# A change to a kernel

A Trainium2 kernel in Tile for eight cores. Each change is traced through the code before it is run; then its result is given, and at the end why.

## The inputs

From the reference program:

~~~python
D_MODEL = 1024
BATCH = 1
SEQ = 1024
DEPTH = 2
N_META = 16
CONV_WIDTH = 4
NORM_EPS = 1e-6
RG_WIDTH = 2 * D_MODEL
RG_BLOCK = 256
RG_BLOCKS = RG_WIDTH // RG_BLOCK
RG_C = 8.0
DN_HEAD_DIM = 128
DN_QK_HEADS = D_MODEL // DN_HEAD_DIM
DN_V_HEADS = 2 * DN_QK_HEADS
DN_QK_WIDTH = DN_QK_HEADS * DN_HEAD_DIM
DN_V_WIDTH = DN_V_HEADS * DN_HEAD_DIM
DN_CONV_CH = 2 * DN_QK_WIDTH + DN_V_WIDTH
DN_PROJ = DN_CONV_CH + DN_V_WIDTH + 4 * DN_V_HEADS
CHUNK = 64
N_A_LAYERS = (DEPTH + 1) // 2
N_B_LAYERS = DEPTH // 2
kernel_name = "hybrid_rglru_gdn_meta_encoder"
_drawn_inputs = setup_float32
def setup_float32(seed: int = 0) -> dict:
    key = jax.random.key(0)
    ks = jax.random.split(key, 16)
    nrm = jax.random.normal
    f32 = jnp.float32
    a0 = jax.random.uniform(ks[8], (N_A_LAYERS, 2, RG_WIDTH), f32, 0.9, 0.999)
    dt = jax.random.uniform(ks[13], (N_B_LAYERS, 2, DN_V_HEADS), f32, 0.001, 0.1)
    return {
        "x": nrm(ks[0], (BATCH, SEQ, D_MODEL), f32),
        "meta_tokens": nrm(ks[1], (N_META, D_MODEL), f32),
        "norm_w": 1.0 + 0.1 * nrm(ks[2], (DEPTH, 2, D_MODEL), f32),
        "rg_w_in": nrm(ks[3], (N_A_LAYERS, D_MODEL, 2 * RG_WIDTH), f32) * D_MODEL ** -0.5,
        "rg_conv_w": nrm(ks[4], (N_A_LAYERS, CONV_WIDTH, RG_WIDTH), f32) * CONV_WIDTH ** -0.5,
        "rg_conv_b": 0.01 * nrm(ks[5], (N_A_LAYERS, RG_WIDTH), f32),
        "rg_gate_w": nrm(ks[6], (N_A_LAYERS, 2, 2, RG_BLOCKS, RG_BLOCK, RG_BLOCK), f32) * RG_BLOCK ** -0.5,
        "rg_gate_b": 0.1 * nrm(ks[7], (N_A_LAYERS, 2, 2, RG_BLOCKS, RG_BLOCK), f32),
        "rg_lambda": jnp.log(a0) - jnp.log1p(-a0),
        "rg_w_out": nrm(ks[9], (N_A_LAYERS, RG_WIDTH, D_MODEL), f32) * RG_WIDTH ** -0.5,
        "dn_w_in": nrm(ks[10], (N_B_LAYERS, D_MODEL, DN_PROJ), f32) * D_MODEL ** -0.5,
        "dn_conv_w": nrm(ks[11], (N_B_LAYERS, CONV_WIDTH, DN_CONV_CH), f32) * CONV_WIDTH ** -0.5,
        "dn_a_log": jnp.log(jax.random.uniform(ks[12], (N_B_LAYERS, 2, DN_V_HEADS), f32, 1.0, 16.0)),
        "dn_dt_bias": jnp.log(jnp.expm1(dt)),
        "dn_norm_w": 1.0 + 0.1 * nrm(ks[14], (N_B_LAYERS, DN_HEAD_DIM), f32),
        "dn_w_out": nrm(ks[15], (N_B_LAYERS, DN_V_WIDTH, D_MODEL), f32) * DN_V_WIDTH ** -0.5,
    }
def setup_float32(seed=0):
    import zlib
    import numpy as np
    out = dict(_drawn_inputs(seed))
    spreads = {}
    factors = {}
    for name, (base, spread) in spreads.items():
        noise = np.random.default_rng([zlib.crc32(name.encode()), seed]).standard_normal(out[name].shape)
        drawn = base * np.exp(spread * noise) if base else spread * noise
        out[name] = __import__('jax').numpy.asarray(drawn.astype(out[name].dtype))
    for name, factor in factors.items():
        out[name] = (out[name] * factor).astype(out[name].dtype)
    return out
def setup_inputs():
    return {k: jnp.asarray(v).astype(jnp.bfloat16) for k, v in setup_float32(0).items()}
~~~

## The kernel

This version passes the check below. Parts that the changes do not touch are left out, as marked.

~~~python
from concourse import mybir, bass
from concourse.kernels.custom_comms.mesh import tile_mesh_alltoall_device
BF = mybir.dt.bfloat16
F32 = mybir.dt.float32
A = mybir.AluOpType
AF = mybir.ActivationFunctionType
G8 = [list(range(8))]
R8 = ("core_a", "core_b", "hbm")
EPS = 1e-6
T = 1040
TOKCH = [(0, 400), (400, 384), (784, 256)]
def input_shard_spec():
    return {
        "rg_conv_w": (None, None, R8),
        "rg_conv_b": (None, R8),
        "rg_gate_w": (None, None, None, R8, None, None),
        "rg_gate_b": (None, None, None, R8, None),
        "rg_lambda": (None, None, R8),
        "dn_a_log": (None, None, R8),
        "dn_dt_bias": (None, None, R8),
    }
def bc(ap, n, axis):
    ap = ap.unsqueeze(axis)
    shape = list(ap.shape)
    shape[axis] = n
    return ap.broadcast_to(shape)
class Act:
    TABLED = (AF.Exp, AF.Ln, AF.Tanh, AF.Silu, AF.Sqrt)
    def __init__(self, tc):
        self.tc, self.s = tc, tc.nc.scalar
        self.seen, self.fence = [], None
        self.info = mybir.DependencyInfo(mybir.DependencyClass.NoSync, mybir.DependencyReason.DATA)
    def phase(self, name):
        f = self.s.preload_act_table_set(name)
        for i in self.seen + ([self.fence] if self.fence is not None else []):
            self.tc.add_manual_dep(f.ins, i.ins.name, self.info, reason="activation phase")
        self.seen, self.fence = [], f
    def activation(self, out, in_, func, **kw):
        i = self.s.activation(out, in_, func, **kw)
        if func in self.TABLED:
            if self.fence is not None:
                self.tc.add_manual_dep(i.ins, self.fence.ins.name, self.info, reason="activation phase")
            self.seen.append(i)
        return i
    def __getattr__(self, n):
        return getattr(self.s, n)
LNEXP, TANHEXP, SQRT, SILU = "natural_log_exp_and_others", "exp_and_others", "sqrt_and_others", "silu_and_others"
def kernel(tc, ins, outs):
    nc = tc.nc
    V, P, PE, SY = nc.vector, nc.gpsimd, nc.tensor, nc.sync
    S = Act(tc)
# ... lines 52 to 56 left out
    def exchange2(os_, is_, **pattern):
        with tc.collective(replica_groups=G8, shared_outs=os_, sems=2) as cc:
            inc = [cc.remote_dma_broadcast_einops(o, i, remote_sem=s_, **pattern) for o, i, s_ in zip(os_, is_, cc.sems)]
            for o, n, s_ in zip(os_, inc, cc.sems):
                cc.wait_inc(s_, n, acquire=[o])
    from contextlib import ExitStack
    es = ExitStack()
    with es:
        cst = es.enter_context(tc.sbuf_pool(name="cst", bufs=1))
        def ctile(shape, dt, name):
            return cst.tile(shape, dt, name=name)
# ... lines 68 to 80 left out
        def wtile(shape, dt, name):
            return pw_.tile(shape, dt, name=name)
# ... lines 83 to 88 left out
        wo1 = pwo.tile([128, 8, 2, 1024], BF, name="wo1")
        hT = pwo.tile([128, 8, 130], BF, name="hT")
        oA = [pwo.tile([128, 8, 130], BF, name=f"oA{c}") for c in range(2)]
        ot = [pwo.tile([128, 8, 130], BF, name=f"ot{c}") for c in range(2)]
# ... lines 93 to 95 left out
        w1 = pa.tile([128, 8, 512], BF, name="w1")
        gw = pa.tile([128, 2, 2, 2, 256], BF, name="gw")
        xo = pa.tile([128, 1024], BF, name="xo")
        mo = pa.tile([2, 1024], BF, name="mo")
        prow = pa.tile([54, 128], BF, name="prow")
        prow2 = pa.tile([17, 128], BF, name="prow2")
        xT = pa.tile([128, 8, T], BF, name="xT")
        xb = pa.tile([128, 2, T + 3], BF, name="xb")
        zs = pa.tile([128, 2, T], BF, name="zs")
        xc = pa.tile([128, 2, T], BF, name="xc")
        rsx = pa.tile([128, T], F32, name="rsx")
        px = esx.enter_context(tc.sbuf_pool(name="px", bufs=1))
        xin = [px.tile([128, 4, 1024], BF, name=f"xin{i}") for i in range(2)]
        xm = px.tile([16, 1024], BF, name="xm")
# ... lines 110 to 159 left out
        def sel(o, i, pat, base, cm, op=A.is_ge, fill=0.0):
            P.affine_select(out=o, in_=i, pattern=pat, compare_op=op, fill=fill, base=base, channel_multiplier=cm)
# ... lines 162 to 207 left out
        def mmA(name):
            return psA.tile([128, 512], F32, name=name, tag="mm", bufs=5)
        def col(i):
            return pc[:, i:i + 1]
        with tc.psum_pool(name="psT", bufs=1) as psT:
            def params():
                pT = psT.tile([128, 8, 128], BF, name="pT", tag="tp", bufs=3)
                PE.transpose(pT[:, 0, 0:54], prow[:], ident[0:54, 0:54])
                V.tensor_copy(pc[:, 0:54], pT[:, 0, 0:54])
            def fold(h):
                for k in range(8):
                    V.tensor_scalar(w1[:, k, 256 * h:256 * h + 256], w1[:, k, 256 * h:256 * h + 256], col(o_nw + k), None, A.mult)
            sqx = px.tile([128, 8, 400], BF, name="sqx")
            groups = ((0, 1, 2, 3), (4, 5, 6), (7, 8))
            for gi, (g0, gn) in enumerate(TOKCH):
                for t in groups[gi]:
# ... lines 224 to 227 left out
                    pT = psT.tile([128, 8, 128], BF, name="pT", tag="tp", bufs=3)
# ... lines 229 to 245 left out
            pT = psT.tile([128, 8, 128], BF, name="pT", tag="tp", bufs=3)
            PE.transpose(pT[:, 0, 0:17], prow2[:], ident[0:17, 0:17])
            V.tensor_copy(pc[:, 54:71], pT[:, 0, 0:17])
            pT = psT.tile([128, 8, 128], BF, name="pT", tag="tp", bufs=3)
# ... lines 250 to 252 left out
            pT = psT.tile([128, 8, 128], BF, name="pT", tag="tp", bufs=3)
# ... lines 254 to 258 left out
        with tc.sbuf_pool(name="sA", bufs=1, reuse_waits="tile") as sA, tc.sbuf_pool(name="wkA", bufs=2, reuse_waits="tile") as wkA:
            dgA = sA.tile([128, 2, 4, 128], BF, name="dgA")
# ... lines 261 to 263 left out
            hgb = sA.tile([128, 8], F32, name="hgb")
            V.tensor_scalar(hgb[:], pc[:, o_gb:o_gb + 8], 0.5, None, A.mult)
            lam = pc[:, o_lam:o_lam + 4]
            sp = sA.tile([128, 4, 4], F32, name="sp")
# ... lines 268 to 271 left out
            V.tensor_scalar(sp[:, 2, :], sp[:, 0, :], 0.0, None, A.max)
            V.tensor_tensor(sp[:, 3, :], sp[:, 1, :], sp[:, 2, :], A.add)
            csh = sA.tile([128, 4], F32, name="csh")
            cs1 = sA.tile([128, 4], F32, name="cs1")
# ... lines 276 to 278 left out
            P.memset(xb[:, :, T + 1:T + 3], 0.0)
            def proj(m, evac):
                for (t0, n) in TOKCH:
                    pp = mmA("pp")
                    for k in range(8):
                        PE.matmul(pp[:, 0:n], lhsT=w1[:, k, 128 * m:128 * m + 128], rhs=xT[:, k, t0:t0 + n], start=(k == 0), stop=(k == 7))
                    evac(pp, t0, n)
            for c in range(2):
                proj(c, lambda pp, t0, n: V.tensor_tensor(xb[:, c, 1 + t0:1 + t0 + n], pp[:, 0:n], rsx[:, t0:t0 + n], A.mult))
            for k in range(8):
                P.tensor_scalar(wB[:, k, 0:768], wB[:, k, 0:768], col(o_nw + 16 + k), None, A.mult)
            V.tensor_tensor(wab[:], wab[:], bc(pc[:, o_nw + 16:o_nw + 24], 8, 2), A.mult)
            S.phase(TANHEXP)
            for c in range(2):
                for (t0, n) in TOKCH:
# ... lines 294 to 298 left out
                    else:
                        V.tensor_scalar(xc[:, c, t0:t0 + n], pp[:, 0:n], col(o_cb + c), None, A.add)
            def zev(c):
                def f(pp, t0, n):
                    V.tensor_tensor(zs[:, c, t0:t0 + n], pp[:, 0:n], rsx[:, t0:t0 + n], A.mult)
                return f
            pend, hlast = {}, []
            def gates(c, d):
                tr = wkA.tile([128, T], F32, name="tr", tag="f32", bufs=6)
                ti = wkA.tile([128, T], BF, name="ti", bufs=4)
                for g, dst in ((0, tr), (1, ti)):
# ... lines 310 to 315 left out
                    if g == 0:
                        av = wkA.tile([128, T], F32, name="av", tag="f32", bufs=6)
                        a2 = wkA.tile([128, T], F32, name="a2", tag="f32", bufs=6)
# ... lines 319 to 321 left out
                        V.tensor_scalar(a2[:], a2[:], -1.0, None, A.max)
                V.tensor_scalar(ti[:], ti[:], 1.0, None, A.add)
                V.tensor_tensor(ti[:], ti[:], xc[:, c, :], A.mult)
                pend[c, d] = (av, a2, ti)
            def zproj(c):
                proj(2 + c, zev(c))
            def zgate(c):
                tz = wkA.tile([128, T], BF, name="tz", bufs=1)
                S.activation(tz[:], zs[:, c], AF.Tanh, scale=0.5)
                V.tensor_scalar(tz[:], tz[:], 1.0, None, A.add)
                V.tensor_tensor(zs[:, c], tz[:], zs[:, c], A.mult)
            def roots(c):
                for d in range(2):
                    av, a2, ti = pend[c, d]
                    sq = wkA.tile([128, T], BF, name="sq")
                    S.activation(sq[:], a2[:], AF.Sqrt, bias=one1[:])
                    V.tensor_tensor(ti[:], ti[:], sq[:], A.mult)
                    pend[c, d] = (av, ti)
            def scans(c):
                hh = []
                for d in range(2):
                    av, ti = pend[c, d]
                    h = wkA.tile([128, T], BF, name=f"h{d}")
                    if d == 0:
                        V.tensor_tensor_scan(h[:], av[:], ti[:], 0.0, A.mult, A.add)
                    else:
                        V.tensor_tensor_scan(h[:, ::-1], av[:, ::-1], ti[:, ::-1], 0.0, A.mult, A.add)
                    hh.append(h)
                hlast[:] = hh
                hs = wkA.tile([128, T], BF, name="hs", bufs=1)
                V.tensor_tensor(hs[:], hh[0][:], hh[1][:], A.add)
                V.tensor_tensor(oA[c][:, :, 0:2], hs[:, 0:16].rearrange("p (r t) -> p r t", t=2), zs[:, c, 0:16].rearrange("p (r t) -> p r t", t=2), A.mult)
                V.tensor_tensor(oA[c][:, :, 2:130], hs[:, 16:].rearrange("p (r t) -> p r t", t=128), zs[:, c, 16:].rearrange("p (r t) -> p r t", t=128), A.mult)
# ... lines 355 to 375 left out
        def warm(psum, rhs, n, behind=None):
            for _ in range(n):
                m = PE.matmul(psum, lhsT=ones[:], rhs=rhs, start=True, stop=True)
                if behind is not None:
                    tc.add_manual_dep(m.ins, behind.ins.name, S.info, reason="order")
        with tc.sbuf_pool(name="sM", bufs=1) as sM:
            pwm = mmA("pwm")
            h1 = sM.tile([128, 8, 130], F32, name="h1")
            py = [psM.tile([128, 512], F32, name=f"py{b}") for b in range(3)]
            def pyv(m):
                return py[m // 3][:, (m % 3) * 130:(m % 3) * 130 + 130]
            for c in range(2):
                if c == 1:
                    warm(pwm[:], hlast[0][:, 0:512], 18, behind)
                for m in range(8):
                    for r in range(8):
                        behind = PE.matmul(pyv(m), lhsT=wo1[:, r, c, 128 * m:128 * m + 128], rhs=ot[c][:, r, :], start=(c == 0 and r == 0 and m % 3 == 0), stop=(c == 1 and r == 7), skip_group_check=True)
            w1q = sM.tile([128, 8], F32, name="w1q")
            V.tensor_scalar(w1q[:], pc[:, o_nw + 8:o_nw + 16], 0.25, None, A.mult)
            grp = [(0, 3), (3, 3), (6, 2)]
            sqy = sM.tile([128, 8, 130], BF, name="sqy")
            yw = sM.tile([128, 8, 130], BF, name="yw")
# ... lines 398 to 404 left out
            rs = sM.tile([128, 2, 130], F32, name="rs")
            rsb = sM.tile([128, 130], BF, name="rsb")
            S.activation(rs[:, 0, :], pss[:, 0:130], AF.Ln, scale=1.0 / 1024, bias=epsb[:])
            S.activation(rsb[:], rs[:, 0, :], AF.Exp, scale=-0.5)
            sq1 = sM.tile([128, 8, 130], BF, name="sq1")
            pss2 = mmA("pss2")
            for q in range(2):
                k4 = slice(4 * q, 4 * q + 4)
                V.tensor_tensor(yw[:, k4], yw[:, k4], bc(rsb[:], 4, 1), A.mult)
                V.tensor_tensor(h1[:, k4], yw[:, k4], hT[:, k4], A.add)
                S.activation(sq1[:, k4], h1[:, k4], AF.Square)
                for m in range(4 * q, 4 * q + 4):
# ... lines 417 to 420 left out
            for q in range(2):
                k4 = slice(4 * q, 4 * q + 4)
                y2 = sM.tile([128, 4, 130], BF, name=f"y2_{q}")
# ... lines 424 to 442 left out
        R = {}
        ready = set()
        done = set()
        NPS = {"ps": 6, "pq": 2}
        def ps(name, tag="ps"):
            return psD.tile([128, 4, 128], F32, name=name, tag=tag, bufs=NPS[tag])
        def psl(name, tag="ps"):
            return psD.tile([128, 512], F32, name=name, tag=tag, bufs=NPS[tag])
        def tr(p, i, src, C):
            K = src.shape[0]
            PE.matmul(p[0:C, i, 0:K], lhsT=src, rhs=ident[0:K, 0:K], start=True, stop=True)
        def w(name, tag, bufs):
            return wD.tile([128, 4, 128], BF, name=name, tag=tag, bufs=bufs)
        cps = {}
        def cpt(c):
            if c not in cps:
                cps[c] = sB.tile([128, T + 3], BF, name="cp", bufs=2)
                V.memset(cps[c][:, 0:1], 0.0)
                V.memset(cps[c][:, T + 1:T + 3], 0.0)
            return cps[c]
        agm = sB.tile([128, 8, 8, 2], BF, name="agm")
# ... lines 464 to 466 left out
        def agk(k, r0, r1):
            return ag[k // 4][:, r0:r1, k % 4, 2:130]
        SEG = ((None, 0, 16), (0, 16, 512), (4, 528, 512))
        wcol = (128, 0, 256, 384, 512, 640)
        def bproj(c, si):
            r, t0, n = SEG[si]
            pp = psl("pp", "pq")
            for k in range(8):
                rhs = agm[:, k, :] if r is None else agk(k, r, r + 4)
                PE.matmul(pp[:, 0:n], lhsT=wB[:, k, wcol[c]:wcol[c] + 128], rhs=rhs, start=(k == 0), stop=(k == 7))
            if c >= 4:
                (S.copy if si == 1 else V.tensor_copy)(zb[:, c - 4, t0 - 16:t0 - 16 + n], pp[:, 0:n])
            elif c >= 2:
                V.tensor_copy(cpt(c)[:, 1 + t0:1 + t0 + n], pp[:, 0:n])
            else:
                S.copy(cpt(c)[:, 1 + t0:1 + t0 + n], pp[:, 0:n])
        def bconv(c, t0, n):
# ... lines 484 to 487 left out
            if c == 0:
                ek = sB.tile([128, 400], F32, name="ek", bufs=2)
# ... lines 490 to 497 left out
        def kproj(q):
            for si in range(3):
                r, t0, n = SEG[si]
                for k in range(4 * q, 4 * q + 4):
                    rhs = agm[:, k, :] if r is None else agk(k, r, r + 4)
                    PE.matmul(kpp[si][:, 0:n], lhsT=wB[:, k, 128:256], rhs=rhs, start=(k == 0), stop=(k == 7))
                if q == 1:
                    S.copy(cpt(0)[:, 1 + t0:1 + t0 + n], kpp[si][:, 0:n])
        pab = psl("pab")[:, 0:72].rearrange("p (t e) -> p t e", e=8)
        for q in range(2):
            for t in (1, 2, 3, 4, 5, 6, 7, 8, 0):
                n = 16 if t == 0 else 128
                for k in range(4 * q, 4 * q + 4):
                    lhs = agm[:, k, :] if t == 0 else ag[q][:, t - 1, k % 4, 2:130]
                    PE.matmul(pab[0:n, t, :], lhsT=lhs, rhs=wab[:, k, :], start=(t == 1 and k == 0), stop=(k == 7), skip_group_check=True)
            kproj(q)
        for (t0, n) in TOKCH:
            bconv(0, t0, n)
        ab = sB.tile([128, 9, 8], F32, name="ab")
# ... lines 517 to 519 left out
        sp = sB.tile([128, 4, 9, 4], F32, name="spB")
        V.tensor_tensor(sp[:, 0], ab[:, :, 0:4], bc(albf[:, 4:8], 9, 1), A.add)
        V.tensor_scalar(sp[:, 1], sp[:, 0], -1.0, None, A.mult)
        V.tensor_tensor(sp[:, 1], sp[:, 1], sp[:, 0], A.min)
        S.activation(sp[:, 1], sp[:, 1], AF.Exp)
        S.activation(sp[:, 1], sp[:, 1], AF.Ln, bias=one1[:])
        V.tensor_scalar(sp[:, 0], sp[:, 0], 0.0, None, A.max)
        V.tensor_tensor(sp[:, 0], sp[:, 0], sp[:, 1], A.add)
        ea = sB.tile([128, 4], F32, name="ea")
        S.activation(ea[:], albf[:, 0:4], AF.Exp)
# ... lines 530 to 536 left out
        V.tensor_scalar(sp[:, 2], sp[:, 2], 0.0, None, A.max)
        V.tensor_tensor(sp[:, 3], sp[:, 3], sp[:, 2], A.add)
        pg = psl("pg")[:, 0:180].rearrange("p (i e) -> p i e", e=36)
        ggf = gg[:].rearrange("p c d -> p (c d)")
# ... lines 541 to 543 left out
        sc = sB.tile([128, 2, 9, 4], F32, name="sc")
# ... lines 545 to 552 left out
        ic8 = sD.tile([128, 8], BF, name="ic8")
        V.tensor_reduce(ic8[:], ident[:].rearrange("p (n b) -> p b n", b=8), mybir.AxisListType.X, A.max)
        ic16 = sD.tile([128, 16], BF, name="ic16")
        V.tensor_reduce(ic16[:], ident[:].rearrange("p (n b) -> p b n", b=16), mybir.AxisListType.X, A.max)
        hmk = sD.tile([128, 3, 2], F32, name="hmk")
        for lv, b in ((0, 16), (1, 32), (2, 64)):
            V.tensor_reduce(hmk[:, lv, 0:1], bd[b // 2].rearrange("p (n b) -> p n b", b=b)[:, :, 0:b // 2], mybir.AxisListType.XY, A.max)
            V.tensor_scalar(hmk[:, lv, 1:2], hmk[:, lv, 0:1], -1.0, 1.0, A.mult, A.add)
        Yx = [sD.tile([128, 4, 128], BF, name=f"Yx{i}") for i in range(4)]
        for y in Yx:
            P.tensor_copy(y[:], bc(ident[:], 4, 1))
        Pz = sD.tile([16, 2, 16], BF, name="Pz")
        P.memset(Pz[:], 0.0)
        def geom(c):
            if c == 0:
                return 16, slice(0, 16), 1, 2
            return 128, slice(16 + 128 * (c - 1), 16 + 128 * c), 2, 4
        def dhb(t, C, c, nd):
            return bc(t[0:C, c, 0:nd], 128, 2)
        def l2norm(i):
            for (t0, n) in TOKCH:
                tt = slice(t0, t0 + n)
                sqk = sB.tile([128, 400], BF, name="sqk", bufs=2)
                rk = sB.tile([128, 400], BF, name="rk", bufs=2)
                ln = sB.tile([128, 400], F32, name="ln", bufs=2)
# ... lines 578 to 587 left out
        def decay(c):
# ... lines 589 to 591 left out
            Dt = sD.tile([128, 4, 128], BF, name=f"QK{c}")
            r["QK"] = Dt
            def gc_row(p, dh, **kw):
                PE.matmul(p[0:C, dh, 0:C], lhsT=bc(gg[0:C, c, dh], C, 1), rhs=um[0:C, dh // 2, 0:C], **kw)
            if c > 0:
# ... lines 597 to 599 left out
                qd = sD.tile([128, 4, 128], BF, name=f"qd{c}")
# ... lines 601 to 608 left out
        def front(c):
# ... lines 610 to 614 left out
            kk = wD.tile([128, 128], BF, name="kk", bufs=2)
            S.copy(kk[0:C, 0:C], pk[0:C, 0, 0:C])
            Pm = w("Pm", "Pm", 8) if c else wD.tile([16, 2, 16], BF, name="Pm0", bufs=1)
# ... lines 618 to 628 left out
            tokk = wD.tile([128, 128], BF, name="tokk", bufs=9)
            S.copy(tokk[0:C], pt[0:C, 0])
            r["tokk"] = tokk
            kt = sD.tile([128, 4, 128], BF, name=f"kt{c}")
            r["kt"] = kt
            r["PO"] = []
        def offdiag(c):
            r = R[c]
            for m in (mo16, mo32, mo64, mo128):
                PO = w("PO", "PO", 32)
                E = P if m is mo128 or m is mo64 else V
                E.tensor_tensor(PO[:], r["Pm"][:], bc(m[:], 4, 1), A.mult)
                r["PO"].append(PO)
            ke = r["ke"] = r["Pm"]
            P.tensor_tensor(ke[:], bc(r["tokk"][:], 4, 1), dhb(kes, 128, c, 4), A.mult)
        def ktail(c):
            C, tk, ndir, nd = geom(c)
            r = R[c]
            P.tensor_tensor(r["kt"][0:C, 0:nd, :], bc(r["tokk"][0:C, :], nd, 1), dhb(kts, C, c, nd), A.mult)
        def qside(c):
            C, tk, ndir, nd = geom(c)
            r = R[c]
            pk = ps("pk", "pq")
            PE.matmul(pk[:, 0, :], lhsT=kq[:, 0, tk], rhs=kq[:, 1, tk], start=True, stop=True)
            kqs = wD.tile([128, 128], BF, name="kqs", bufs=2)
            S.copy(kqs[:], pk[:, 0, :])
            V.tensor_tensor(r["QK"][:], r["QK"][:], bc(kqs[:], 4, 1), A.mult)
            P.tensor_tensor(r["qd"][:], r["qd"][:], bc(kq[:, 1, tk], 4, 1), A.mult)
        def vtok(c):
            C, tk, ndir, nd = geom(c)
            pt = ps("pt", "pq")
            for i in range(2):
                tr(pt, i, vv[:, i, tk], C)
            if c == 0:
                tokv = sD.tile([128, 2, 128], BF, name="tokv0")[:]
            else:
                tokv = vv[:, :, tk]
            S.copy(tokv[0:C], pt[0:C, 0:2])
            R.setdefault(c, {})["tokv"] = tokv
        def project(cs):
            for c in cs:
                for si in range(3):
                    if c >= 4 and si == 0:
                        continue
                    bproj(c, si)
                    yield
                if c < 4:
                    for (t0, n) in TOKCH:
                        bconv(c, t0, n)
                        yield
        def vstage():
            yield from project((1, 2, 3))
            S.phase(SILU)
            for h in range(2):
                S.activation(vv[:, h], vv[:, h], AF.Silu)
            S.activation(kq[:, 1], kq[:, 1], AF.Silu)
            ktail(0)
            yield
            for c in ALL:
                vtok(c)
                yield
# ... lines 690 to 693 left out
                wo2[r0 + r] = (v, r, n)
        def load_wo2():
            for r0, (v, r, n) in wo2.items():
                if r == 0:
                    SY.dma_start(out=v, in_=ins["dn_w_out"][0][256 * r0:256 * (r0 + n), :].rearrange("(r c p) n -> p r c n", p=128, c=2))
        def qstage():
            yield from project((4, 5))
            load_wo2()
            for h in range(2):
                S.activation(zb[:, h], zb[:, h], AF.Silu)
                V.tensor_scalar(zb[:, h], zb[:, h], col(o_dn), None, A.mult)
            S.phase(LNEXP)
            yield
            yield from l2norm(1)
            for c in (4, 5, 3, 6, 2, 7, 1, 8):
                while "Pm" not in R[c]:
                    yield
                qside(c)
                yield
        def prep0():
            uc = None
            for it in range(15):
                pu = psD.tile([128, 32, 16], F32, name="pu", tag="ps", bufs=6)
                for dh in range(2):
                    PE.matmul(pu[0:16, dh, :], lhsT=Pz[0:16, dh, 0:16], rhs=ic16[0:16, :] if uc is None else uc[:, dh, :], start=True, stop=True)
                uc = wD.tile([16, 2, 16], BF, name="uc0", bufs=2)
                V.tensor_tensor(uc[:], pu[0:16, 0:2, :], bc(ic16[0:16, :], 2, 1), A.add)
                yield
            pt = ps("pt")
            for h in range(2):
                tr(pt, h, uc[:, h, :], 16)
            X0 = sD.tile([128, 2, 16], BF, name="X0")
            S.copy(X0[0:16], pt[0:16, 0:2, 0:16])
            R[0]["X"] = X0
            ready.add(0)
        def prep(pi, full):
            nf = len(full)
            units = [(c, 2 * d + h) for d in range(2) for c in full for h in range(2)]
            nu = len(units)
            uc = None
            for it in range(7):
                pu = psD.tile([128, 64, 8], F32, name="pu", tag="ps", bufs=6)
                for u, (c, dh) in enumerate(units):
                    PE.matmul(pu[:, u, :], lhsT=R[c]["Pd"][:, dh, :], rhs=ic8[:] if uc is None else uc[:, u, :], start=True, stop=True)
                uc = wD.tile([128, 8, 8], BF, name="uc", tag="uc", bufs=9)
                V.tensor_tensor(uc[:], pu[:, 0:nu, :], bc(ic8[:], nu, 1), A.add)
                if it % 2:
                    yield
            b = 8
            U = uc
            UT = {}
            def ux(ci, dh):
                return (dh // 2) * 2 * nf + 2 * ci + dh % 2
            def expT():
                for ci, c in enumerate(full):
                    ue = w("ue", "ue", 4)
                    for d in range(2):
                        V.tensor_tensor(ue[:, 2 * d:2 * d + 2].rearrange("p u (n b) -> p u n b", b=b), bc(U[:, ux(ci, 2 * d):ux(ci, 2 * d) + 2, :], 128 // b, 2), bc(bd[b].rearrange("p (n b) -> p n b", b=b), 2, 1), A.mult)
                    pt = ps("pt")
                    for dh in range(4):
                        tr(pt, dh, ue[:, dh, :], 128)
                    ut = w("ut", "ut", 8)
                    S.copy(ut[:], pt[:])
                    UT[c] = ut
                    yield
            yield from expT()
            for lv in range(3):
                Un = wD.tile([128, 8, 2 * b], BF, name=f"un{lv}", bufs=3)
                npc = nf
                for c0 in range(0, len(full), npc):
                    def yx(ci, dh):
                        return (dh // 2) * 2 * npc + 2 * (ci - c0) + dh % 2
                    def v3(t):
                        return t[:, 0:npc * 4 * b].rearrange("p (u e) -> p u e", e=b)
                    py_ = psl("py_")
                    pyv_ = v3(py_)
                    for ci in range(c0, c0 + npc):
                        for dh in range(4):
                            PE.matmul(pyv_[:, yx(ci, dh), :], lhsT=R[full[ci]]["PO"][lv][:, dh, :], rhs=U[:, ux(ci, dh), :], start=True, stop=True)
                    Y = wD.tile([128, 256], BF, name="Y", tag="Y", bufs=3)
                    Yv = v3(Y)
                    S.copy(Yv, pyv_)
                    yield
                    pz = psl("pz")
                    pzv = v3(pz)
                    for ci in range(c0, c0 + npc):
                        for dh in range(4):
                            PE.matmul(pzv[:, yx(ci, dh), :], lhsT=UT[full[ci]][:, dh, :], rhs=Yv[:, yx(ci, dh), :], start=True, stop=True)
                    for d in range(2):
                        uu = slice(ux(c0, 2 * d), ux(c0, 2 * d) + 2 * npc)
                        yy = slice(2 * npc * d, 2 * npc * d + 2 * npc)
                        zo, uo = (slice(0, b), slice(b, 2 * b)) if d == 0 else (slice(b, 2 * b), slice(0, b))
                        V.scalar_tensor_tensor(Un[:, uu, zo], U[:, uu, :], hmk[:, lv, d:d + 1], pzv[:, yy, :], A.mult, A.add)
                        V.tensor_scalar(Un[:, uu, uo], U[:, uu, :], hmk[:, lv, 1 - d:2 - d], None, A.mult)
                    yield
                U = Un
                b *= 2
                yield from expT()
            for ci, c in enumerate(full):
                r = R[c]
                p_ = ps("py3")
                for dh in range(4):
                    PE.matmul(p_[:, dh, 0:64], lhsT=r["PO"][3][:, dh, :], rhs=U[:, ux(ci, dh), :], start=True, stop=True)
                y = r["Yx"] = Yx[(2 * pi + ci) % 4]
                for d in range(2):
                    hf = slice(64 * d, 64 * d + 64)
                    V.tensor_tensor(y[:, 2 * d:2 * d + 2, hf], p_[:, 2 * d:2 * d + 2, 0:64], bc(ident[:, hf], 2, 1), A.add)
            yield
            for ci, c in enumerate(full):
                r = R[c]
                pX = ps("px")
                for dh in range(4):
                    PE.matmul(pX[:, dh, :], lhsT=r["Yx"][:, dh, :], rhs=UT[c][:, dh, :], start=True, stop=True)
                X = sD.tile([128, 4, 128], BF, name=f"X{c}")
                S.copy(X[:], pX[:])
                r["X"] = X
            yield
            for ci, c in enumerate(full):
                r = R[c]
                pw = ps("pw")
                for dh in range(4):
                    PE.matmul(pw[:, dh, :], lhsT=r["ke"][:, dh, :], rhs=r["X"][:, dh, :], start=True, stop=True)
                wT = sD.tile([128, 4, 128], BF, name=f"wT{c}")
                (S.copy if ci else V.tensor_copy)(wT[:], pw[:])
                r["wT"] = wT
                ktail(c)
                ready.add(c)
            yield
        chain_tag = ["ps"]
        def chain(d, h):
            order = list(range(0, 9)) if d == 0 else list(range(8, 0, -1))
            Sc = None
            dh = 2 * d + h
            for c in order:
                while c not in ready or "tokv" not in R[c]:
                    yield
                r = R[c]
                C = r["C"]
                r["S", dh] = Sc
                pv = psl("pv", chain_tag[-1])
                PE.matmul(pv[0:C, 0:128], lhsT=r["X"][0:C, dh, 0:C], rhs=r["tokv"][0:C, h, :], start=True, stop=Sc is None)
                if Sc is not None:
                    PE.matmul(pv[0:C, 0:128], lhsT=r["wT"][:, dh, 0:C], rhs=Sc[:], start=False, stop=True)
                vn = sD.tile([128, 128], BF, name=f"vn{c}_{dh}")
                S.copy(vn[0:C], pv[0:C, 0:128])
                r["vn", dh] = vn
                yield
                if c == order[-1]:
                    done.add((c, dh))
                    return
                pS = psl("pS", chain_tag[-1])
                Sn = sD.tile([128, 128], BF, name=f"S{c}_{dh}")
                PE.matmul(pS[:, 0:128], lhsT=r["kt"][0:C, dh, :], rhs=vn[0:C], start=True, stop=True)
                if Sc is None:
                    V.tensor_copy(Sn[:], pS[:, 0:128])
                else:
                    V.scalar_tensor_tensor(Sn[:], Sc[:], gt[:, c, dh:dh + 1], pS[:, 0:128], A.mult, A.add)
                Sc = Sn
                done.add((c, dh))
                yield
        ofl = {}
        pf_ = []
        def outp(h):
            for gi, cs in enumerate(((3, 4, 5, 6), (1, 2, 7, 8))):
                while not all((c, 2 * d + h) in done for c in cs for d in range(2)):
                    yield
                po = ps("po")
                for i, c in enumerate(cs):
                    r = R[c]
                    ops = []
                    for d in range(2):
                        dh = 2 * d + h
                        if r["S", dh] is not None:
                            ops.append((r["S", dh][:], r["qd"][:, dh, :]))
                        ops.append((r["vn", dh][:], r["QK"][:, dh, :]))
                    for k, (l, rr) in enumerate(ops):
                        PE.matmul(po[:, i, :], lhsT=l, rhs=rr, start=(k == 0), stop=(k == len(ops) - 1))
                def pick(t):
                    return t[:, h, 256:768] if gi == 0 else t[:, h, :].rearrange("p (g t) -> p g t", t=256)[:, ::3]
                def shape(t):
                    t = t[:].rearrange("p c t -> p (c t)")
                    return t if gi == 0 else t.rearrange("p (g t) -> p g t", t=256)
                s = sD.tile([128, 4, 128], BF, name="osq", bufs=2)
                S.activation(s[:], po[:], AF.Square)
                of = sD.tile([128, 4, 128], BF, name="of", bufs=2)
                V.tensor_tensor(shape(of), shape(po), pick(zb), A.mult)
                yield
                pn = ps("pn")
                PE.matmul(pn[:], lhsT=ones[:], rhs=s[:], start=True, stop=True)
                ro = sD.tile([128, 4, 128], F32, name="ro", bufs=1)
                S.activation(ro[:], pn[:], AF.Ln, scale=1.0 / 128, bias=epsb[:])
                rb = sD.tile([128, 4, 128], BF, name="rb", bufs=1)
                S.activation(rb[:], ro[:], AF.Exp, scale=-0.5)
                V.tensor_tensor(pick(oT), shape(of), shape(rb), A.mult)
                yield
            ofl[h] = sB.tile([128, T + 3], BF, name="cp", bufs=2)[:, 0:1024].rearrange("p (r t) -> p r t", t=128)
            tile_mesh_alltoall_device(tc, ofl[h], oT[:, h].rearrange("p (r t) -> p r t", t=128), replica_groups=G8)
            yield
            if h == 0:
                pf_.extend([psl("pf0"), psl("pf1")])
            for q in range(2):
                for r in range(8):
                    PE.matmul(pf_[q][:], lhsT=ofl[h][:, r, :], rhs=wo2[r][0][:, wo2[r][1], h, 512 * q:512 * q + 512], start=(h == 0 and r == 0), stop=(h == 1 and r == 7))
                    if r % 2 and h == 0:
                        yield
        oT = kq[:, :, 16:T]
        PAIRS = [(1, 8), (2, 7), (3, 6), (4, 5)]
        ALL = [0] + [c for p in PAIRS for c in p]
        def run(gens, until=None):
            gens = list(gens)
            while gens and not (until is not None and until not in gens):
                for g in list(gens):
                    try:
                        next(g)
                    except StopIteration:
                        gens = [x for x in gens if x is not g]
            return gens
        def seq(*gs):
            for g in gs:
                yield from g
        vs = vstage()
        def with_proj(cs, f, n=1):
            for c in cs:
                f(c)
                for _ in range(n):
                    next(vs)
        for _ in l2norm(0):
            pass
        def stream(pi):
            for c in PAIRS[pi]:
                decay(c)
                yield
            for c in PAIRS[pi]:
                front(c)
                yield
            for c in PAIRS[pi]:
                offdiag(c)
            if pi == 0:
                decay(0)
                front(0)
            yield from prep(pi, PAIRS[pi])
        def after(n, g):
            for _ in range(n):
                yield
            yield from g
        last = after(9, stream(3))
        qs = qstage()
        rest = run([stream(0), after(3, stream(1)), after(6, stream(2)), last, vs, after(6, prep0())], until=vs)
        rest = run(rest + [chain(0, 0), chain(1, 0), after(8, chain(0, 1)), after(8, chain(1, 1)), qs], until=last)
        chain_tag.append("ps")
        rest = run(rest + [outp(0), outp(1)], until=qs)
        run(rest)
        esW.close()
        with tc.sbuf_pool(name="sF", bufs=1, reuse_waits="tile") as sF:
            psF = psD
            ss = sF.tile([128, 4], F32, name="ss")
            jk = sF.tile([128, 2, 512], BF, name="jk")
            for q in range(2):
                S.activation(jk[:, q], pf_[q][:], AF.Square, accum_out=ss[:, q:q + 1])
            V.tensor_tensor(ss[:, 2:3], ss[:, 0:1], ss[:, 1:2], A.add)
            S.activation(ss[:, 2:3], ss[:, 2:3], AF.Ln, scale=1.0 / 1024, bias=epsb[:])
            S.activation(ss[:, 3:4], ss[:, 2:3], AF.Exp, scale=-0.5)
            ft = sF.tile([128, 2, 512], F32, name="ft")
            fos = [sF.tile([128, 512], BF, name=f"fo{q}") for q in range(2)]
            cq = [slice(512 * q, 512 * q + 512) for q in range(2)]
            V.scalar_tensor_tensor(ft[:, 0], pf_[0][:], ss[:, 3:4], nw3[:, cq[0]], A.mult, A.mult)
            fo_i = V.tensor_tensor(fos[0][:], ft[:, 0], h1t[:, cq[0]], A.add)
            i = V.scalar_tensor_tensor(ft[:, 1], pf_[1][:], ss[:, 3:4], nw3[:, cq[1]], A.mult, A.mult)
            tc.add_manual_dep(i.ins, fo_i.ins.name, S.info, reason="order")
            V.tensor_tensor(fos[1][:], ft[:, 1], h1t[:, cq[1]], A.add)
            fas = [sF.tile([128, 8, 512], BF, name=f"fa{q}") for q in range(2)]
            exchange2([a[:] for a in fas], [f[:] for f in fos], repeat="R p f -> S p R f")
            for q in range(2):
                c = slice(512 * q, 512 * q + 512)
                SY.dma_start(out=out[0].rearrange("(r p) d -> p r d", p=128)[:, :, c], in_=fas[q][:])
        psD_.close()
        esw.close()
~~~

## The check

Each version is built for the chip and then run in the instruction-level simulator with its race detector on. The run must end, and the outputs must be finite and agree with the reference within bounds. A version can fail by a data race, a semaphore race, a deadlock, NaN or inf, wrong values, a read of memory that it has not written, or a refusal by the build. The simulator fills memory that was never written with NaN and refuses most reads of bytes that still belong to an earlier tile. Tile gives a tile its slot at its first write; tiles of one tag take their slots in the order in which the code first writes them, while other ready work may be reordered; a deadlock over slots is found when the kernel is built. The race detector takes semaphore waits and drains, with what follows from them, as order. Queue order serves between TensorE's matmuls and transposes, except in the row-tile case below; on another engine it does not order a compute instruction's write after an earlier compute instruction's read, whatever the distance. It also counts as data races, when nothing orders them, two engines on one PSUM bank and 32-partition quadrant, reads included; two matmuls from different row tiles of one tiling mode into one bank and quadrant; and two Pool instructions in which different Q7 cores both read or both write the same 16 partitions, the cores being counted from each operand's start partition. A wait on an engine's compute instruction covers its earlier compute instructions. Most reads of SBUF or PSUM bytes last written under another tensor's name are refused, padding included.

## Change 1, to the kernel above

~~~diff
--- before.py
+++ after.py
@@ -939,7 +939,7 @@
         last = after(9, stream(3))
         qs = qstage()
         rest = run([stream(0), after(3, stream(1)), after(6, stream(2)), last, vs, after(6, prep0())], until=vs)
-        rest = run(rest + [chain(0, 0), chain(1, 0), after(8, chain(0, 1)), after(8, chain(1, 1)), qs], until=last)
+        rest = run(rest + [chain(0, 0), chain(1, 0), chain(0, 1), chain(1, 1), qs], until=last)
         chain_tag.append("ps")
         rest = run(rest + [outp(0), outp(1)], until=qs)
         run(rest)
~~~

### Trace

1. The diff has one hunk. In the second `run`, `after(8, chain(0, 1))` and `after(8, chain(1, 1))` become bare `chain(0, 1)` and `chain(1, 1)`. No tile, shape, tag or semaphore is renamed. What moves is the trace order of the h=1 chains (`pv`, `pS` in tag "ps", `vn`, `S` in `sD`) and of `outp(1)`, which waits for them.

2. Are the chains' inputs ready earlier? A chain yields while `c not in ready or "tokv" not in R[c]`. `vs` makes 18 yields in `project`, one after `ktail(0)`, and nine in `vtok`, so it ends in round 29 with every `tokv` and `kt0` traced. Stream 0 has 4 + 3 + 2 + 12 + 3 = 24 yields, so its pair is ready in round 24, and the others in rounds 27, 30 and 33. `prep0` makes 0 ready in round 22. This closes on the guard.

3. Can the "ps" slots deadlock? In `chain`, `pv` is written by matmuls and read by `S.copy` before the yield, and `pS` is read by Vector before its yield. No chain holds a bank across a yield, and six buffers serve the tag. `S{c}_{dh}` and `vn{c}_{dh}` have distinct names for h=1. This closes.

4. The chains by round, starting at 30 and taking two rounds per chunk:
   - chain(0,0): c=0 in 30/31, c=3 in 36/37, c=6 done in 43, c=8 done in 47.
   - chain(1,0): c=8 in 30/31, c=3 done in 41, c=1 done in 45.
   - None meets an unready chunk: c=4 is reached at 38, c=5 in the backward chain at 36, both after 33.
   - The h=1 chains formerly ran eight rounds later (c=8 done in 55). Now they finish in the same rounds as h=0.

5. `outp` by round. Both instances stand behind the chains in the list, `outp(0)` first. Group (3,4,5,6) opens in 43, its second half is 44. Group (1,2,7,8) opens in 47, its second half is 48. The alltoall is 49, and the `pf_` loop starts in 50. Formerly `outp(1)` reached its alltoall in 57 and its loop in 58. The tail of `qs` lies between, but stopping on it only changes which `run` call drives the same ordered list.

6. Do the rotating tiles suffer from the lockstep? `osq` and `of` have two buffers, and one of each per h is live across the yield. `ro` and `rb` are written and consumed inside one step. `po` is read before the yield. The two "cp" tiles for `ofl` match `bufs=2`. This closes.

7. Is the accumulation in `pf_` still ordered? The loop has `start=(h == 0 and r == 0), stop=(h == 1 and r == 7)` and yields only under `if r % 2 and h == 0`. For h=0 that is eight yields: formerly rounds 50 to 57, with q=1, r=6,7 issued in 57, just ahead of `outp(1)` in 58. The eight removed rounds were exactly this margin.

8. Now in round 50 `outp(0)` creates `pf0` and `pf1`, issues q=0, r=0 with start and r=1, and yields. `outp(1)` then runs without a yield: q=0, r=0..7 into `pf_[0]`, the last with stop, then q=1, r=0..7 into `pf_[1]`, all with `start=False`. `outp(0)` issues its q=1, r=0 with `start=True` only in round 54.

9. The first matmul ever traced into `pf1` therefore has no start. Its slot is one of six "ps" banks, used many times before. The Trainium skill's PSUM page says such a matmul adds where the written-bit is set, and bits stay set until a first matmul clears them. Every earlier tenant left bits set on some columns: `po` on its last 128, `pn` on all 512. The output covers all 512 columns and 128 partitions, so some elements accumulate onto bytes of an earlier tile. That accumulate needs the old value, under another tile's name.

10. What follows if that is let through? The start matmul in round 54 clears the bank's bits and overwrites, so the whole h=1 product is lost from output columns 512..1023 and the `ss` norm is wrong too. By the written-bits alone `pf_[0]` would still sum correctly: its start came first and the rest only add, though h=0 terms follow the stop. TensorE issue order keeps these writes in this order, so no race stands ahead of it.

11. Weighing: the misordered start on `pf1` is fixed by the trace order. Met first is the accumulation onto an earlier tile's bank, expected to be refused as a read of another tile's data. Next come wrong values from the discarded h=1 half. A group check is a lesser possibility. The forecast is a stale read, with wrong values as the close alternative.

Verdict before the run: it reads memory that it has not written, or goes out of bounds (chance of passing: 3 in 100).

### Result

The version read memory that it had not written, or went out of bounds.

~~~text
concourse.bass_interp.WorkerFailure: Worker process crashed during simulation: 1 (exit code 1), 2 (exit code 1), 3 (exit code 1), 4 (exit code 1), 5 (exit code 1), 6 (exit code 1), 7 (exit code 1), 8 (exit code 1)
Worker 1 raised RuntimeError: Attempt to read data for psum tensor pf1_3578 (id: 352) accessed memory that's potentially conflicting with
- pv_3504 (line 450, id: 346)
(The other workers' errors are in this exception's `raised`, and on stderr.)
~~~

## Trying a fix

Steps 8 and 9 found it: `pf1_3578` is `pf_[1]`, whose first matmul, from `outp(1)`, lacks a start. `pv_3504` is an earlier "ps" tenant of that bank. `outp(1)` must not begin its product before `outp(0)` has traced all of its own.

~~~diff
--- before.py
+++ after.py
@@ -892,4 +892,6 @@
             if h == 0:
                 pf_.extend([psl("pf0"), psl("pf1")])
+            while h == 1 and "pf" not in done:
+                yield
             for q in range(2):
                 for r in range(8):
@@ -897,4 +899,5 @@
                     if r % 2 and h == 0:
                         yield
+            done.add("pf")
         oT = kq[:, :, 16:T]
         PAIRS = [(1, 8), (2, 7), (3, 6), (4, 5)]
~~~

`outp(0)` traces its starts on both banks in rounds 50 to 57 and sets the mark in 58; `outp(1)`, next in the list, then adds and stops, as before the change. The four chains stay in lockstep. No new tile is made, and the mark is always reached. What remains new is the pair of alltoalls traced in round 49 and the closer use of `osq`, `of`, `ro` and `rb`, whose buffers suffice. A pass is likely. Chance of passing: 88 in 100.

The patched version passed the check.

The pass agrees with the missing start, which the message shows, as the fault; the patched version was not run on a chip. The gate cures it: h=0's product is again traced whole before h=1's. That is more than the missing start alone requires: the one on `pf1` is traced in round 54. It gives up only the earlier entry of `outp(1)` into the product loop, round 50 instead of 58. Its work up to the alltoall still moves eight rounds forward. The wait and the mark were tested together only.

## Why change 1 failed

The PSUM page of the Trainium skill gives the rule: a matmul without the first flag adds where the written-bit is set, and VectorE or ScalarE reads do not clear it. The earlier tenant's matmuls had set the bits on columns 0 to 127. Before the change, nothing but the eight-round lag of `outp(1)` kept h=1's product behind h=0's start on `pf1`, for which four rounds would do; on `pf0` the list order alone does so, even in the changed version.

A chip would be harmed too (not run): by the same page the late start overwrites `pf1`, so h=1's product is lost from output columns 512 to 1023.

The trace in hindsight. The forecast was right, and by the real cause. Steps 7 to 9 decided it, and they hold. The message settles which tile stood in the slot, a `pv`, which step 9 had not named. Round 29 in step 2 assumes no yield in the left-out lines after the `vtok` loop; the eight-round shift does not depend on it. Step 10's loss of h=1's sum in `pf1` cannot occur in the patched version, since h=1 now follows the whole h=0 loop. The group check, left open in step 11, did not refuse first.

To carry over. When a change shifts generators that issue matmuls into one shared PSUM accumulation, recount the rounds and check that the matmul with `start=True` on each bank is still traced before every other matmul into it.
